# A change to a kernel

A Trainium2 kernel in Tile. Each change is traced through the code before it is run; then its result is given, and at the end why.

## The inputs

From the reference program:

~~~python
D_MODEL = 1024
BATCH = 1
SEQ = 2048
DEPTH = 1
CTX_LEN = 256
GRID_W = 64
RET_HEADS = 4
RET_DK = 128
RET_DV = 128
RET_CHUNK = 128
RET_W = RET_HEADS * RET_DV
RET_SCALE = RET_DK ** -0.5
ATT_HEADS = 8
ATT_KV_HEADS = 2
ATT_GROUP = ATT_HEADS // ATT_KV_HEADS
ATT_HD = 64
ATT_W = ATT_HEADS * ATT_HD
ATT_SCALE = ATT_HD ** -0.5
Q_BLOCK = 128
MIX_W = RET_W + ATT_W
D_FF = 4 * D_MODEL
ROPE_BASE = 10000.0
EPS = 1e-6
RQ_OFF = 0
RK_OFF = RQ_OFF + RET_HEADS * RET_DK
RV_OFF = RK_OFF + RET_HEADS * RET_DK
RG_OFF = RV_OFF + RET_W
AQ_OFF = RG_OFF + RET_W
AK_OFF = AQ_OFF + ATT_W
AV_OFF = AK_OFF + ATT_KV_HEADS * ATT_HD
D_IN = AV_OFF + ATT_KV_HEADS * ATT_HD
SPLIT_IDX = [RK_OFF, RV_OFF, RG_OFF, AQ_OFF, AK_OFF, AV_OFF]
kernel_name = "hybrid_retention_gqa_dit_layer"
_drawn_inputs = setup_inputs
def setup_inputs(seed: int = 0) -> dict:
    key = jax.random.key(seed)
    ks = jax.random.split(key, 17)
    f32 = jnp.float32
    nrm = lambda k, shape, s: jax.random.normal(k, shape, f32) * s
    base_rate = -(5.0 + jnp.arange(RET_HEADS, dtype=f32)) * np.float32(np.log(2.0))
    return {
        "x": nrm(ks[0], (BATCH, SEQ, D_MODEL), 1.0),
        "c": nrm(ks[1], (BATCH, D_MODEL), 1.0),
        "ctx": nrm(ks[2], (BATCH, CTX_LEN, D_MODEL), 1.0),
        "c_ctx": nrm(ks[3], (D_MODEL,), 1.0),
        "w_mod": nrm(ks[4], (DEPTH, D_MODEL, 6 * D_MODEL), 0.01),
        "b_mod": nrm(ks[5], (DEPTH, 6 * D_MODEL), 0.02),
        "norm1_g": 1.0 + nrm(ks[6], (DEPTH, D_MODEL), 0.02),
        "norm2_g": 1.0 + nrm(ks[7], (DEPTH, D_MODEL), 0.02),
        "w_in": nrm(ks[8], (DEPTH, D_MODEL, D_IN), D_MODEL ** -0.5),
        "w_out": nrm(ks[9], (DEPTH, MIX_W, D_MODEL), MIX_W ** -0.5),
        "ret_log_rate": base_rate[None, None, :] + nrm(ks[10], (DEPTH, 2, RET_HEADS), 0.05),
        "ret_gn_g": 1.0 + nrm(ks[11], (DEPTH, RET_W), 0.02),
        "q_norm_g": 1.0 + nrm(ks[12], (DEPTH, ATT_HD), 0.02),
        "k_norm_g": 1.0 + nrm(ks[13], (DEPTH, ATT_HD), 0.02),
        "w_ff1": nrm(ks[14], (DEPTH, D_MODEL, D_FF), D_MODEL ** -0.5),
        "w_ff2": nrm(ks[15], (DEPTH, D_FF, D_MODEL), D_FF ** -0.5),
        "final_norm_g": 1.0 + nrm(ks[16], (D_MODEL,), 0.02),
    }
def setup_inputs(seed=0):
    import zlib
    import numpy as np
    out = dict(_drawn_inputs(seed))
    spreads = {}
    factors = {'ctx': 4.538,
     'c_ctx': 7.475,
     'norm1_g': 8.0,
     'norm2_g': 8.0,
     'ret_gn_g': 8.0,
     'q_norm_g': 8.0,
     'k_norm_g': 8.0,
     'final_norm_g': 2.86}
    for name, (base, spread) in spreads.items():
        noise = np.random.default_rng([zlib.crc32(name.encode()), seed]).standard_normal(out[name].shape)
        drawn = base * np.exp(spread * noise) if base else spread * noise
        out[name] = jnp.asarray(drawn.astype(out[name].dtype))
    for name, factor in factors.items():
        out[name] = (out[name] * factor).astype(out[name].dtype)
    return out
~~~

## The kernel

This version passes the check below. Parts that the changes do not touch are left out, as marked.

~~~python
import math
from contextlib import ExitStack
import numpy as np
import concourse.bass as bass
import concourse.tile as tile
from concourse import mybir
from concourse._compat import with_exitstack
from concourse.masks import make_identity
F32 = mybir.dt.float32
F32R = mybir.dt.float32r
F16 = mybir.dt.float16
BF16 = mybir.dt.bfloat16
# ... lines 13 to 16 left out
PSUM = bass.MemoryType.PSUM
DRAM = bass.MemoryType.DRAM
P = 128
D = 1024
KT = D // P
SEQ = 2048
# ... lines 23 to 28 left out
HD = 64
# ... lines 30 to 35 left out
C_RQ, C_RK, C_RV, C_RG, C_AQ, C_AKV = 0, 512, 1024, 1536, 2048, 2560
# ... lines 37 to 41 left out
def layer_kernel(ctx: ExitStack, tc: tile.TileContext, a: dict, out: bass.AP):
    nc = tc.nc
    mm = nc.tensor.matmul
    const = ctx.enter_context(tc.tile_pool(name="const", bufs=1, reuse_waits="tile"))
    dram = ctx.enter_context(tc.tile_pool(name="dram", bufs=1, space=DRAM))
    ident = const.tile([P, P], F32, name="ident")
    make_identity(nc, ident)
    def split(hi, lo, src, eng=None):
        nc.scalar.activation(hi, src, AF.Copy)
        (eng or nc.vector).tensor_tensor(lo, src, f32(hi), op=ALU.subtract)
    def rsqrt(pool, src, n, scale, tag):
        v, y, z = (pool.tile([P, 8], F32, name=f"r{x}_{tag}", tag=f"r{x}")[:, :n] for x in "vyz")
        nc.vector.tensor_scalar(v, src, scale, EPS, op0=ALU.mult, op1=ALU.add)
        nc.vector.tensor_single_scalar(y.bitcast(I32), v.bitcast(I32), 1, op=ALU.arith_shift_right)
        nc.vector.tensor_scalar(
            y.bitcast(I32), y.bitcast(I32), -1.0, float(0x5F3759DF), op0=ALU.mult, op1=ALU.add
        )
        for _ in range(3):
            nc.vector.tensor_mul(z, y, y)
            nc.vector.scalar_tensor_tensor(z, z, -0.5, v, op0=ALU.mult, op1=ALU.mult)
            nc.vector.scalar_tensor_tensor(y, z, 1.5, y, op0=ALU.add, op1=ALU.mult)
# ... lines 63 to 70 left out
    kt_d = scratch("kt", NT, [P, 512])
# ... lines 72 to 75 left out
    h2_d = scratch("h2", NT, [P, KT, P])
    x1_d = scratch("x1", NT, [P, D])
    gate_d = [dram.tile([D], F32, name=f"gate{r}", tag=f"gate{r}") for r in range(2)]
    a1 = const.tile([P, 2, KT], F32, name="a1")
    s1 = const.tile([P, 2, KT], F32, name="s1")
    a2 = const.tile([P, KT], F32, name="a2")
    s2 = const.tile([P, KT], F32, name="s2")
    keep = ctx.enter_context(ExitStack())
    kp = keep.enter_context(tc.tile_pool(name="kp", bufs=1, reuse_waits="tile"))
# ... lines 85 to 90 left out
    class Group:
        def __init__(self, n, t, g):
            self.n, self.t, self.g = n, t, g
            self.p, self.hi, self.lo, self.s, self.m = {}, {}, {}, {}, {}
        def load(self, pool=None, tag="q32", bufs=1):
            self.q = (pool or qp).tile([P, 2, 4, P], F32, name="q32", tag=tag, bufs=bufs)
            for e in range(2):
                src = aq_d[self.t][64 * e : 64 * e + 64, :, 2 * self.g : 2 * self.g + 2]
                q = self.q.rearrange("p x (j e) t -> p x j e t", e=2)
                nc.sync.dma_start(q[:64, :, :, e], src)
                nc.sync.dma_start(q[64:, 0, :, e], src[:, 0])
        def convert(self, pool=None, tag="qr", bufs=3):
            self.qr = (pool or qp).tile([P, 2, 4, P], F32R, name="qr", tag=tag, bufs=bufs)
# ... lines 104 to 108 left out
        def piece(self, i, pool=None, tag="mp"):
            m = self.m[i] = (pool or psS).tile([P, 512], F32, name="mp", tag=tag)
            h, r = i // 9 * 2, i % 9
            if r < 8:
                k = ks[:, self.g, r % 4 * 512 : (r % 4 + 1) * 512]
                mm(m, self.qr[:, 0, h + r // 4], k, start=True, stop=True)
            else:
                for e in range(2):
                    k = ks[:, self.g, 2048:]
                    mm(m[:, 256 * e : 256 * e + 256], self.qr[:, 0, h + e], k, start=True, stop=True)
        def maximum(self, i):
            h, r = i // 9, i % 9
            m = self.m.pop(i)
            if r < 8:
                src, dst = m, self.nm[:, h, r // 4, r % 4 : r % 4 + 1]
            else:
                src, dst = m.rearrange("p (e k) -> p e k", e=2), self.nm[:, h, :, 4]
            nc.vector.tensor_reduce(dst, src, axis=AX.X, op=ALU.max, negate=True)
# ... lines 127 to 131 left out
        def turn(self):
            self.m = psS.tile([P, 4, P], F32, name="mp", tag="mp")
            for h in range(4):
                nc.tensor.transpose(self.m[:, h], self.mt[:, h], ident)
        def rows(self):
# ... lines 137 to 139 left out
        def scores(self, kt):
            ps = self.s[kt] = psS.tile([P, 512], F32, name="st", tag="st")
            k = slice(kt * P, (kt + 1) * P)
            q = self.qr.rearrange("p x h t -> p x (h t)")
            mm(ps, ks[:, self.g, k], q[:, 0], start=True, stop=False)
            mm(ps, ks2[:, self.g, k], q[:, 1], start=False, stop=True)
        def exp(self, kt):
            if kt % 2 == 0:
                self.p[kt // 2] = pp.tile([P, 2, 512], F32, name="p32", tag="p32")
            nc.scalar.activation(self.p[kt // 2][:, kt % 2], self.s.pop(kt), AF.Exp, bias=shift)
# ... lines 150 to 152 left out
        def low(self, j, i=None):
# ... lines 154 to 156 left out
            if i is None:
# ... lines 158 to 160 left out
        def values(self, j):
            if j == 0:
                self.o = [psV.tile([P, 2, VW], F32, name=f"o{b}", tag=f"o{b}") for b in range(2)]
                for o in self.o:
                    mm(o, zeros, wv[:, 0, :2, :VW], start=True, stop=False)
            hi, lo = self.hi.pop(j), self.lo.pop(j)
            for i in range(2):
                v = wv[:, self.g, 2 * j + i]
                for h in range(4):
                    o = self.o[h // 2][:, h % 2]
                    c = slice(h * P, (h + 1) * P)
                    last = 2 * j + i == NK - 1 and h % 2 == 1
                    mm(o[:, : HD + 1], lo[:, i, c], v[:, : HD + 1], start=False, stop=False)
                    mm(o, hi[:, i, c], v[:, :VW], start=False, stop=last)
        def evacuate(self):
            self.so = op.tile([P, 4, VW], F32, name="so", tag="so")
            nc.scalar.activation(self.so[:, :2], self.o[0], AF.Copy)
            nc.scalar.activation(self.so[:, 2:], self.o[1], AF.Copy)
        def invert(self):
            self.r = sm.tile([P, 4], F32, name="r", tag="r")
            nc.vector.reciprocal(self.r, self.so[:, :, HD])
            nc.vector.tensor_scalar_mul(self.r, self.r, inv)
        def combine(self, ats=None):
            if ats is None:
                at = self.at = op.tile([P, 4, HD], F32, name="at", tag="at")
            else:
                if self.g == 0:
                    ats[self.t] = room_tile(SLOTS["ma"])
                at = ats[self.t][:, 4 * HD * self.g : 4 * HD * (self.g + 1)]
                at = at.rearrange("p (h d) -> p h d", h=4)
            nc.gpsimd.tensor_tensor(at, self.so[:, :, :HD], self.so[:, :, HD + 1 :], op=ALU.add)
            nc.gpsimd.tensor_tensor(at, at, bc(self.r.unsqueeze(2), [P, 4, HD]), op=ALU.mult)
        def store(self):
            dst = att_d[self.t][:, 4 * HD * self.g : 4 * HD * (self.g + 1)]
            nc.sync.dma_start(dst, self.at.rearrange("p h d -> p (h d)"))
    order = [(t, g) for t in range(NT - 1, -1, -1) for g in range(2)]
    groups = [Group(n, *o) for n, o in enumerate(order)]
    with ExitStack() as st:
        xp = st.enter_context(tc.tile_pool(name="xp", bufs=4, reuse_waits="tile"))
        tp = st.enter_context(tc.tile_pool(name="tp", bufs=2, reuse_waits="tile"))
        hp = st.enter_context(tc.tile_pool(name="hp", bufs=6, reuse_waits="tile"))
        wp = st.enter_context(tc.tile_pool(name="wp", bufs=6, reuse_waits="tile"))
        sg = st.enter_context(tc.tile_pool(name="sg", bufs=3, reuse_waits="tile"))
        op = st.enter_context(tc.tile_pool(name="op", bufs=2, reuse_waits="tile"))
        sm = st.enter_context(tc.tile_pool(name="sm", bufs=3, reuse_waits="tile"))
        one = st.enter_context(tc.tile_pool(name="one", bufs=1, reuse_waits="tile"))
        psM = st.enter_context(tc.tile_pool(name="psM", bufs=1, space=PSUM, reuse_waits="tile"))
        psT = st.enter_context(tc.tile_pool(name="psT", bufs=2, space=PSUM, reuse_waits="tile"))
        psO = st.enter_context(tc.tile_pool(name="psO", bufs=5, space=PSUM, reuse_waits="tile"))
        cc = one.tile([P, KT, 2], F32, name="cc")
        nc.sync.dma_start(cc, a["cc"])
        nc.scalar.activation(cc, cc, AF.Silu)
        cst = one.tile([P, KT, 2, 16], F32, name="cst")
        nc.vector.tensor_copy(cst, bc(cc.unsqueeze(3), [P, KT, 2, 16]))
        n1 = one.tile([P, KT], F32, name="n1")
        n2 = one.tile([P, KT], F32, name="n2")
        nc.sync.dma_start(n1, a["n1"])
        nc.sync.dma_start(n2, a["n2"])
        def columns(b, n):
            ps = psT.tile([P, 4, P], F32, name="psx", tag="psx")
# ... lines 221 to 248 stand in the diff
                nc.vector.scalar_tensor_tensor(a1[:, c, f], ps[:, :, 1, c], 1.0, n1[:, f], op0=ALU.add, op1=ALU.mult)
        def store_gate(b, i, r):
            for j in range(2):
                row = b[32 * (i + j) : 32 * (i + j) + 1, :]
                nc.scalar.dma_start(gate_d[r][j * 512 : (j + 1) * 512].unsqueeze(0), row)
        GROUPS = [[("c", 0), ("c", 1)] + [("l", i) for i in range(4)]]
        GROUPS += [[("l", i) for i in range(4, 10)], [("l", i) for i in range(10, 16)]]
        def load_x(tiles):
            res = []
            k = len(tiles)
            ss = sm.tile([P, k], F32, name="ss", tag=f"ss{k}", bufs=2)
            def load(n, kind, i):
                x = xp.tile([P, D], F32, name=f"x_{kind}{i}", tag="x", bufs=6)
                src = a["ctx"] if kind == "c" else a["x"]
                nc.sync.dma_start(x, src[0, i * P : (i + 1) * P, :])
                junk = tp.tile([P, D], BF16, name="junk", tag="junk", bufs=1)
                nc.scalar.activation(junk, x, AF.Square, accum_out=ss[:, n : n + 1])
                res.append(x)
                if n == k - 1:
                    r = rsqrt(sm, ss, k, 1.0 / D, "x")
                    for m, x in enumerate(res):
                        nc.vector.tensor_scalar_mul(x, x, r[:, m : m + 1])
            return [lambda n=n, t=t: load(n, *t) for n, t in enumerate(tiles)], res
        def new_h(tiles):
            hs = []
            for kind, i in tiles:
                hi = hp.tile([P, KT, P], F32R, name=f"hi_{kind}{i}", tag="hhi")
                lo = hp.tile([P, KT, P], F32R, name=f"lo_{kind}{i}", tag="hlo")
                hs.append((hi, lo))
            return hs
        def half_h(kind, x, hi, lo, q):
            c = 1 if kind == "c" else 0
            f = slice(4 * q, 4 * q + 4)
            ps = psT.tile([P, 4, P], F32, name="psx", tag="psx")
            for k in range(4):
                nc.tensor.transpose(ps[:, k, :], x[:, (4 * q + k) * P : (4 * q + k + 1) * P], ident)
            t = tp.tile([P, 4, P], F32, name="t", tag="t")
            nc.vector.tensor_tensor(t, ps, bc(a1[:, c, f].unsqueeze(2), [P, 4, P]), op=ALU.mult)
            nc.gpsimd.tensor_tensor(t, t, bc(s1[:, c, f].unsqueeze(2), [P, 4, P]), op=ALU.add)
            split(hi[:, f], lo[:, f], t)
        def make_h(tiles, xs):
            hs = new_h(tiles)
            for (kind, _), x, h in zip(tiles, xs, hs):
                for q in range(2):
                    half_h(kind, x, *h, q)
            return hs
        def load_w(col, width, ks=range(0, KT, 2)):
            res = []
            for k in ks:
                w = sg.tile([P, 2, 512], F32, name="wst", tag="wst", bufs=4)
                src = a["w_in"][0, k * P : (k + 2) * P, col : col + width]
                nc.sync.dma_start(w[:, :, :width], src.rearrange("(k p) n -> p k n", p=P))
                hi = wp.tile([P, 2, 512], F32R, name="whi", tag="whi")
                lo = wp.tile([P, 2, 512], F32R, name="wlo", tag="wlo")
                split(hi[:, :, :width], lo[:, :, :width], w[:, :, :width])
                res.append((hi, lo))
            return res
        g2 = one.tile([P, 2, 2, HD], F32, name="g2")
        nc.scalar.dma_start(g2.rearrange("p a b c -> p (a b c)"), a["qkg"].partition_broadcast(P))
        gnb = one.tile([P, 512], F32, name="gnb")
        nc.scalar.dma_start(gnb, a["ret_gn_g"][0].partition_broadcast(P))
        def rope(dst, x, c, s, h, d, add_eng):
# ... lines 311 to 322 left out
            add_eng.tensor_tensor(dst, v1, v2, op=ALU.add)
        def head_norm(x, ps, h, tag):
            sq = tp.tile([P, 512], F32, name="sq", tag="junk", bufs=1)
# ... lines 326 to 328 left out
            nc.vector.tensor_reduce(ss, v.rearrange("p (h d) -> p h d", h=h), axis=AX.X, op=ALU.add)
            return rsqrt(sm, ss, h, 1.0 / HD, tag)
        def att_tables(i):
            b = op.tile([P, 2, HD], F32, name="atb", tag="atb")
            nc.scalar.dma_start(b, a["att_cs"][i * P : (i + 1) * P])
            t = op.tile([P, 2, 2, HD], F32, name="att", tag="att")
# ... lines 335 to 337 left out
            b = op.tile([P, 2, P], F32, name="rtb", tag="rtb")
# ... lines 339 to 341 left out
        def post(col, kind, i, ps):
            row = i if kind == "c" else i + NC
            if col == C_RQ or col == C_RK:
                x = op.tile([P, 512], F32, name="xs", tag="xs")
                nc.scalar.activation(x, ps, AF.Copy, scale=RSC if col == C_RK else 1.0)
                if kind == "c":
# ... lines 348 to 360 left out
                if col == C_RK:
                    nc.sync.dma_start(rk_d[row], y)
                def turn(y=y, dst=qt_d[i] if col == C_RQ else kt_d[i]):
                    pt = psT.tile([P, 4, P], F32, name="psx", tag="psx")
                    for h in range(H):
                        nc.tensor.transpose(pt[:, h], y[:, h * P : (h + 1) * P], ident)
                    z = op.tile([P, 4, P], F32, name="zs", tag="xs")
                    nc.scalar.activation(z, pt, AF.Copy)
                    nc.sync.dma_start(dst.rearrange("p (h t) -> p h t", h=H), z)
                later.append(turn)
            elif col == C_RV:
                x = op.tile([P, 512], F32, name="xs", tag="xs")
                nc.scalar.activation(x, ps, AF.Copy)
                nc.sync.dma_start(rv_d[row], x)
            elif col == C_RG:
                x = op.tile([P, 512], F32, name="xs", tag="xs")
# ... lines 377 to 380 left out
            elif col == C_AQ:
                x = op.tile([P, 512], F32, name="xs", tag="xs")
# ... lines 383 to 390 left out
                def turn(y=y):
                    pt = psT.tile([P, 4, P], F32, name="psx", tag="psx")
                    for j in range(4):
                        nc.tensor.transpose(pt[:, j], y[:, j * P : (j + 1) * P], ident)
# ... lines 395 to 400 left out
                later.append(turn)
            else:
                x = op.tile([P, 512], F32, name="xs", tag="xs")
# ... lines 404 to 409 left out
                if kind == "c":
# ... lines 411 to 418 left out
                def turn(kn=kn):
                    pt = psT.tile([P, 4, P], F32, name="psx", tag="psx")
                    for g in range(2):
                        nc.tensor.transpose(pt[:, g], kn[:, g].rearrange("p a b -> p (a b)"), ident)
                    nc.vector.tensor_copy(ks[:, :, row * P : (row + 1) * P], pt[:, :2])
                later.append(turn)
        def value_parts():
            x = {}
            def load():
                nc.vector.memset(wv[:, :, :, HD : HD + 1], 1.0)
                for i in range(3):
                    x[i] = xp.tile([P, 2, 6, HD], F32, name="vn", tag="x", bufs=6)
                    nc.sync.dma_start(x[i], av_d[:, :, 6 * i : 6 * i + 6])
            def greatest():
                w = xp.tile([P, P + 8], F32, name="vma", tag="x", bufs=6)
# ... lines 434 to 441 left out
                nc.sync.dma_start(x["m"], vm_d.partition_broadcast(P))
# ... lines 443 to 455 left out
            return [load, greatest, scale] + [lambda i=i: parts(i) for i in range(3)]
        def decay_tables():
            x = {}
            def load():
                x["rel"] = xp.tile([P, 4, P], F32, name="rel", tag="x", bufs=6)
                nc.sync.dma_start(x["rel"], a["rel"])
                w = x["w"] = xp.tile([P, D], F32, name="dw", tag="x", bufs=6)
                nc.sync.dma_start(w[:, :8], a["ret_log_rate"][0].rearrange("a b -> (a b)").partition_broadcast(P))
                nc.sync.dma_start(w[:, 8:10], a["pos"])
            def rates():
# ... lines 466 to 469 left out
                nc.vector.tensor_scalar(w1, u, -1.0, 1.0, op0=ALU.mult, op1=ALU.add)
                nc.scalar.activation(ln, w1, AF.Ln)
                nc.vector.tensor_scalar(z, u, -1.0, 2.0, op0=ALU.mult, op1=ALU.add)
# ... lines 473 to 475 left out
                nc.vector.tensor_scalar(lg, zz, 1.0 / 17, 1.0 / 15, op0=ALU.mult, op1=ALU.add)
# ... lines 477 to 479 left out
                nc.vector.tensor_mul(lg, lg, z)
                nc.vector.tensor_scalar_mul(lg, lg, -2.0)
                nc.vector.tensor_single_scalar(big, u, 0.5, op=ALU.is_gt)
                nc.vector.tensor_tensor(ln, ln, lg, op=ALU.subtract)
                nc.vector.tensor_mul(ln, ln, big)
                nc.vector.tensor_tensor(lg, lg, ln, op=ALU.add)
            def tables(h):
                rel, lg = x["rel"], x["lg"]
                tmp = x["w"][:, 128 * (h + 1) : 128 * (h + 2)]
                nc.vector.tensor_scalar_mul(tmp, rel[:, 0], lg[:, h : h + 1])
                nc.vector.scalar_tensor_tensor(
                    tmp, rel[:, 1], lg[:, 4 + h : 5 + h], tmp, op0=ALU.mult, op1=ALU.add
                )
                nc.scalar.activation(dT[:, h], tmp, AF.Exp)
                nc.vector.tensor_tensor(dT[:, h], dT[:, h], ident, op=ALU.add)
                nc.scalar.activation(tf[:, h], rel[:, 2], AF.Exp, scale=lg[:, h : h + 1])
                nc.scalar.activation(tb[:, h], rel[:, 3], AF.Exp, scale=lg[:, 4 + h : 5 + h])
            def rest():
                lg, pos = x["lg"], x["w"][:, 8:10]
                nc.scalar.activation(kd[:, 0], lg[:, 0:4], AF.Exp, scale=pos[:, 0:1])
                nc.scalar.activation(kd[:, 1], lg[:, 4:8], AF.Exp, scale=pos[:, 1:2])
                nc.scalar.activation(cd.rearrange("p a b -> p (a b)"), lg, AF.Exp, scale=128.0)
            return [load, rates] + [lambda h=h: tables(h) for h in range(4)] + [rest]
        def first_maximum():
            g = groups[0]
            g.load(xp, "x", 6)
            yield
            g.convert(xp, "x", 6)
            g.convert_low()
            g.minima(kp)
            yield
            for i in range(NK):
                g.piece(i, psM, "mps")
                g.maximum(i)
                yield
        CHUNKS = [(C_AKV, 256), (C_AQ, 512), (C_RK, 512), (C_RV, 512), (C_RQ, 512), (C_RG, 512)]
        PLAN = [CHUNKS] * 3
        def products(ps, h, w, width, ks):
            hi, lo = h
            for k in ks:
                wh, wl = (x[:, k % 2, :width] for x in w[k // 2])
# ... lines 521 to 544 stand in the diff
        for n, (g, c) in enumerate(todo):
            if (g, c) == (2, 1):
                spare += value_parts()
            if (g, c) == (2, 2):
                spare += decay_tables()
            col, width = PLAN[g][c]
            last = c == len(PLAN[g]) - 1
            more = g + 1 < len(GROUPS)
            w_next = None
            if n + 1 < len(todo):
                w_next = load_w(*PLAN[todo[n + 1][0]][todo[n + 1][1]])
            if more and (c == len(PLAN[g]) - 2):
                loads, xs = load_x(GROUPS[g + 1])
                for load in loads:
                    load()
            nxt = []
            for m, (kind, i) in enumerate(GROUPS[g]):
                if not (kind == "c" and col in (C_RQ, C_RG, C_AQ)):
                    ps = begun.pop(m, None) if n == 0 else None
                    if ps is None:
                        ps = psO.tile([P, 512], F32, name="pso", tag="pso")
                        products(ps, hs[m], w, width, range(4))
                    if beside:
                        next(beside, None)
                    products(ps, hs[m], w, width, range(4, KT))
                    todo_ = later[:]
                    later.clear()
                    post(col, kind, i, ps)
                    for fn in todo_:
                        fn()
                    if spare:
                        spare.pop(0)()
                    if (g, c, m) == (2, 2, 0):
                        beside = first_maximum()
                if last and more:
                    nxt += make_h(GROUPS[g + 1][m : m + 1], xs[m : m + 1])
            w = w_next
            if last and more:
                hs = nxt
            if (g, c) in ((0, 1), (0, 2)):
                b = modulation([4 * c, 4 * c + 1, 4 * c + 2, 4 * c + 3])
                ps = columns(b, 4)
# ... lines 587 to 589 left out
                else:
                    store_gate(b, 2, 1)
                    nc.vector.scalar_tensor_tensor(
# ... lines 593 to 596 left out
                        op0=ALU.add,
# ... lines 598 to 601 left out
    def pool(stack, name, bufs=1, **kw):
        return stack.enter_context(tc.tile_pool(name=name, bufs=bufs, reuse_waits="tile", **kw))
# ... lines 604 to 610 left out
    xp = pool(side, "wx", 2, side="right")
# ... lines 612 to 615 left out
    nc.vector.tensor_tensor(unit, ident[:, 64:65], ident[:, 96:97], op=ALU.add)
# ... lines 617 to 623 left out
    def more_keys(g, i):
        s = slice(i * 768, (i + 1) * 768)
# ... lines 626 to 630 left out
    def on(k, phase, fn, *args):
        events.setdefault((k, phase), []).append((fn, args))
    def run(k, phase):
        for fn, args in events.pop((k, phase), ()):
            fn(*args)
    chain, settled = [], set()
    def link():
        if chain:
            chain.pop(0)()
# ... lines 640 to 642 left out
    def rsqrt_chain(src, n, scale, tag, chain=chain):
        v, y, z = (sm.tile([P, n], F32, name=f"c{x}_{tag}", tag=f"c{x}_{tag}") for x in "vyz")
        yi, stt = y.bitcast(I32), nc.vector.scalar_tensor_tensor
        chain.append(lambda: nc.vector.tensor_scalar(v, src, scale, EPS, op0=ALU.mult, op1=ALU.add))
        chain.append(lambda: nc.vector.tensor_single_scalar(yi, v.bitcast(I32), 1, op=ALU.arith_shift_right))
        chain.append(
            lambda: nc.vector.tensor_scalar(yi, yi, -1.0, float(0x5F3759DF), op0=ALU.mult, op1=ALU.add)
        )
        for _ in range(3):
            chain.append(lambda: nc.vector.tensor_mul(z, y, y))
            chain.append(lambda: stt(z, z, -0.5, v, op0=ALU.mult, op1=ALU.mult))
            chain.append(lambda: stt(y, z, 1.5, y, op0=ALU.add, op1=ALU.mult))
# ... lines 655 to 657 left out
    def attention():
        for n, g in enumerate(groups):
            k = NK * n
            if n > 0:
                on(k - 14, "dma", g.load)
# ... lines 663 to 668 left out
            else:
                on(k + NK, "begin", g.load)
# ... lines 671 to 674 left out
            on(k + NK + 2, "cast", g.rows)
# ... lines 676 to 697 left out
    RF = 9
# ... lines 699 to 703 left out
    def room_tile(tag, dtype=F32, shape=(P, 512)):
        return rp.tile(list(shape), dtype, name=tag, tag=tag, bufs=BUFS.get(tag, 1))
    def retention(k0):
        x = {}
        def take(c, *what):
            for w in what:
                src = {"qt": qt_d, "kt": kt_d, "gate": rg_d, "rk": rk_d, "rv": rv_d}[w][c]
                t = x[w, c] = room_tile("o" + w, shape=(P, 4, P))
                nc.sync.dma_start(t.rearrange("p h d -> p (h d)"), src)
# ... lines 713 to 718 left out
        def product(c, b, hs):
            if 0 in hs:
                x["ps", c] = bank(b)
            for h in hs:
                mm(x["ps", c][:, h], x["kw", c][:, h], x["rv", c][:, h], start=True, stop=True)
        def update(d, c, old, to, tag, hs):
            if 0 in hs:
                x[to] = room_tile(tag, shape=(P, 4, P))
            t, ps = x[to], x["ps", c]
            if old is None:
                nc.scalar.activation(t[:, hs[0] : hs[0] + 2], ps[:, hs[0] : hs[0] + 2], AF.Copy)
                return
            for h in hs:
                nc.vector.scalar_tensor_tensor(
                    t[:, h], x[old][:, h], cd[:, d, h : h + 1], ps[:, h], op0=ALU.mult, op1=ALU.add
# ... lines 734 to 736 left out
        def score(c, hs):
            if 0 in hs:
                x["ps", c] = bank(0)
            for h in hs:
                mm(x["ps", c][:, h], x["kt", c][:, h], x["qt", c][:, h], start=True, stop=True)
        def mask(c):
            nc.vector.tensor_tensor(new("at", c), x.pop(("ps", c)), dT, op=ALU.mult)
        def head(c, h):
# ... lines 745 to 747 left out
            mm(ps[:, h], x["qf", c][:, h], x["f", c][:, h], start=True, stop=False)
            mm(ps[:, h], x["qb", c][:, h], x["b", c][:, h], start=False, stop=False)
            mm(ps[:, h], x["at", c][:, h], x["rv", c + NC][:, h], start=False, stop=True)
        def ocopy(c):
            nc.scalar.activation(new("o", c), x.pop(("po", c)), AF.Copy)
        def stats(c, hs):
            if 0 in hs:
                x["st", c] = sm.tile([P, 4, 6], F32, name="bn", tag="bn")
                x["mv", c] = sm.tile([P, 4, 2], F32, name="mv", tag="mv")
            for h in hs:
                nc.vector.bn_stats(x["st", c][:, h], x["o", c][:, h])
            for h in hs:
                nc.vector.bn_aggr(x["mv", c][:, h], x["st", c][:, h])
        def root(c):
# ... lines 762 to 764 left out
            chain.append(
                lambda: nc.vector.scalar_tensor_tensor(mr, mv[:, :, 0], -1.0, r, op0=ALU.mult, op1=ALU.mult)
            )
            chain.append(lambda: settled.add(("gn", c)))
# ... lines 769 to 779 left out
        for n, (d, c) in enumerate(todo):
# ... lines 781 to 783 left out
            on(k, "pe", product, c, n % 2, (0, 1))
            on(k + 1, "pe", product, c, n % 2, (2, 3))
# ... lines 786 to 792 left out
        for n in range(NT):
            c, k = NT - 1 - n, k0 + RF * n
            on(k - 10, "dma", take, c, "qt", "kt")
# ... lines 796 to 802 left out
            if c > 0:
                on(k - 1, "late", weigh, 1, c + NC)
                on(k + 3, "pe", product, c + NC, 0, (0, 1))
                on(k + 4, "pe", product, c + NC, 0, (2, 3))
# ... lines 807 to 819 left out
    def rest_steps(n):
        for _ in range(min(n, len(rest))):
            fn, *args = rest.pop(0)
# ... lines 823 to 825 left out
    def output_weights(k0):
        w_ = {}
        def gates():
            for n in range(2):
                w_["g1", n] = xp.tile([P, 512], F32, name="g1b", tag="u")
                nc.sync.dma_start(w_["g1", n], gate_d[0][n * 512 : (n + 1) * 512].partition_broadcast(P))
        def fetch(k, n):
            w = xp.tile([P, 2, 512], F32, name="wos", tag="xr")
            src = a["w_out"][0, k * P : (k + 2) * P, n * 512 : (n + 1) * 512]
            nc.sync.dma_start(w, src.rearrange("(k p) n -> p k n", p=P))
            w_[k, n], w_[k + 1, n] = w[:, 0], w[:, 1]
        def gate(k, n):
            nc.gpsimd.tensor_tensor(w_[k, n], w_[k, n], w_["g1", n], op=ALU.mult)
        def part(k, n, i, tag):
            x = room_tile(tag, F32R)
            wo.setdefault((k, n), []).append(x)
# ... lines 842 to 847 left out
        at = [RF * (2 * i + 1) + 11 for i in range(7)]
        at += [RF * 15 + i for i in (-5, -2, 3, 5, 7, 11, 13, 15, 17)]
        on(k0, "dma", gates)
        for i in range(2 * KT):
            k, n = i % KT, i // KT
            if i % 2 == 0:
                on(k0 + (at[i - 3] + 3 if i > 3 else 0), "dma", fetch, k, n)
            j = k0 + at[i]
# ... lines 856 to 859 left out
    def output_tile(t, k, direct, first, last):
        y = {}
        def fetch(w, src):
            y[w] = room_tile(SLOTS["m" + w])
            nc.sync.dma_start(y[w], src[t])
# ... lines 865 to 867 left out
        def transpose(w):
            if w == "a" and direct:
                y["a"] = ats.pop(t)
            y["ps"] = bank(1)
            for q in range(4):
                nc.tensor.transpose(y["ps"][:, q], y[w][:, q * P : (q + 1) * P], ident)
# ... lines 874 to 879 left out
                nc.vector.tensor_tensor(y[w, 1], y["ps"], f32(y[w, 0]), op=ALU.subtract)
        def product(n, k):
            if k == 0:
                y["acc", n] = bank(n if last else 0, (P, 512))
            w = "ra"[k // 4]
            hi, lo = y[w, 0][:, k % 4], y[w, 1][:, k % 4]
            wh, wl = wo[k, n]
            mm(y["acc", n], hi, wh, start=k == 0, stop=False)
            mm(y["acc", n], hi, wl, start=False, stop=False)
            mm(y["acc", n], lo, wh, start=False, stop=k == KT - 1)
        def add(n):
            c = slice(n * 512, (n + 1) * 512)
            nc.vector.tensor_tensor(y["x"][:, c], y["acc", n], y["x"][:, c], op=ALU.add)
        def square(n):
            if n == 0:
                y["ss"] = sm.tile([P, 2], F32, name="ss", tag="ss")
            c = slice(n * 512, (n + 1) * 512)
# ... lines 897 to 900 left out
        def root():
            ss = y["ss"]
            chain.append(lambda: nc.vector.tensor_tensor(ss[:, :1], ss[:, :1], ss[:, 1:], op=ALU.add))
            y["r"] = rsqrt_chain(ss[:, :1], 1, 1.0 / D, "f")
            chain.append(lambda: settled.add(("f", t)))
# ... lines 906 to 908 left out
        def transpose_x(q):
            y["ps"] = bank(1)
            for i in range(4):
                nc.tensor.transpose(y["ps"][:, i], y["x"][:, (4 * q + i) * P : (4 * q + i + 1) * P], ident)
        def modulate(q):
            s = slice(4 * q, 4 * q + 4)
            u = y["u", q] = xp.tile([P, 4, P], F32, name="u", tag="u")
            nc.vector.tensor_tensor(u, y["ps"], bc(a2[:, s].unsqueeze(2), [P, 4, P]), op=ALU.mult)
        def shift_(q):
            s = slice(4 * q, 4 * q + 4)
            u = y["u", q]
            nc.gpsimd.tensor_tensor(u, u, bc(s2[:, s].unsqueeze(2), [P, 4, P]), op=ALU.add)
        def store_h(q):
            nc.sync.dma_start(h2_d[t][:, 4 * q : 4 * q + 4], y["u", q])
        on(k - 14, "dma", fetch, "r", ret_d)
# ... lines 924 to 926 left out
        if not direct:
            on(k - 8, "dma", fetch, "a", att_d)
# ... lines 929 to 935 left out
        for j, at in enumerate(places):
            on(k + at, "pe", product, j // 8, j % 8)
        on(k + places[7] + 1 + (not last), "early", add, 0)
        on(k + places[7] + 2 + (not last), "cast", square, 0)
        k += places[15] + 1
        on(k, "early", add, 1)
# ... lines 942 to 945 left out
        if last:
            for q in range(2):
                rest.extend([(f, q) for f in (transpose_x, modulate, shift_, store_h)])
            return k, k + 6
        for q in range(2):
            at = k + 6 + 4 * q
            on(at, "pe", transpose_x, q)
            on(at + 1, "early", modulate, q)
            on(at + 1, "late", shift_, q)
            on(at + 2, "dma", store_h, q)
        return k, at + 3
# ... lines 957 to 962 left out
    for n, t in enumerate(range(NT - 1, -1, -1)):
# ... lines 964 to 968 left out
    FB = 256
# ... lines 970 to 984 left out
    def open_late():
# ... lines 986 to 993 left out
        one = pool(late_ff, "f1", 1, side="right")
        ff["g2"] = one.tile([P, D], F32, name="g2b")
        nc.sync.dma_start(ff["g2"], gate_d[1].partition_broadcast(P))
        ff["fg"] = one.tile([P, D], F32, name="fgb")
        nc.sync.dma_start(ff["fg"], a["final_norm_g"].partition_broadcast(P))
# ... lines 999 to 1007 left out
    def fetch_piece():
# ... lines 1009 to 1013 left out
        if m == 1:
            src = a["w_ff1"][0, 2 * i * P : (2 * i + 2) * P, f0 : f0 + FB]
            nc.sync.dma_start(w.rearrange("p (k n) -> p k n", k=2), src.rearrange("(k p) n -> p k n", p=P))
        else:
            c = slice(n[0] * 512, (n[0] + 1) * 512)
            nc.sync.dma_start(w, a["w_ff2"][0, f0 + i * P : f0 + (i + 1) * P, c])
        fetched.append(w)
    def make_piece(ahead=2):
# ... lines 1022 to 1027 left out
        made.append(None)
# ... lines 1029 to 1033 left out
        else:
            if n[0] == 0:
                w2[b, i] = [ff["w2"].tile([P, D], F32R, name=f"w2{x}", tag=f"w2{x}") for x in ("hi", "lo")]
            c = slice(n[0] * 512, (n[0] + 1) * 512)
# ... lines 1038 to 1040 left out
    def new_h():
        ff["hs"] = [
            [ff["h"].tile([P, KT, 512], F32R, name=f"h2{x}", tag=f"h2{x}{tg}") for x in ("hi", "lo")]
            for tg in range(2)
        ]
# ... lines 1046 to 1048 left out
    def make_h(i, eng=None):
        j, q = i // 2, i % 2
        hi, lo = (x[:, 4 * q : 4 * q + 4, j % 4 * P : (j % 4 + 1) * P] for x in ff["hs"][j // 4])
        split(hi, lo, ff.pop(("u", i)), eng or (nc.vector if i % 2 else nc.gpsimd))
# ... lines 1053 to 1055 left out
    def up_part(b, f, tg, k):
        if k == 0:
            pu[f, tg] = ff["ps1"].tile([P, 512], F32, name="pu", tag="pu")
        ps = pu[f, tg]
        whi, wlo = (x[:, k % 2, f * P : (f + 1) * P] for x in w1[b, k // 2])
        hi, lo = (x[:, k] for x in ff["hs"][tg])
        mm(ps, whi, hi, start=k == 0, stop=False)
        mm(ps, whi, lo, start=False, stop=False)
        mm(ps, wlo, hi, start=False, stop=k == KT - 1)
    def up_out(f, tg):
        r = ff["r"].tile([P, 512], F32, name="r", tag="r")
        nc.scalar.activation(r, pu.pop((f, tg)), AF.Relu)
# ... lines 1068 to 1070 left out
    def down(b, m, n, acc):
        c = slice(n * 512, (n + 1) * 512)
        ps = ff["ps2"][(2 * m + n) // 2 % len(ff["ps2"])].tile([P, 512], F32, name="pd", tag="pd")
        for f in range(NF):
            uh, ul = (x[:, m % 4 * P : (m % 4 + 1) * P] for x in us[f, m // 4])
            wh, wl = (x[:, c] for x in w2[b, f])
            mm(ps, uh, wh, start=f == 0, stop=False)
            mm(ps, uh, wl, start=False, stop=False)
            mm(ps, ul, wh, start=False, stop=f == NF - 1)
        nc.vector.tensor_tensor(acc[:, c], ps, acc[:, c], op=ALU.add)
# ... lines 1081 to 1087 left out
    def finish(t, acc, r, spread=False, c=slice(0, D)):
# ... lines 1089 to 1096 left out
    def prelude(k0, k1):
        on(k0, "begin", open_early)
        on(k0, "begin", new_h)
# ... lines 1100 to 1106 left out
        for n, job in enumerate(jobs):
# ... lines 1108 to 1118 left out
        for i, t in enumerate(halves[0]):
            on(k1 + (5, 6, 7, 16, 18, 20, 22, 24)[i], "dma", lambda t=t: accs.append(load_acc(t)))
        for i, (f, tg) in enumerate(UP):
            k = k0 + 14 + 8 * i
            for kt in range(KT):
                on(k + kt, "pe", up_part, 0, f, tg, kt)
# ... lines 1125 to 1133 left out
    with tc.manual_schedule():
# ... lines 1135 to 1140 left out
        def roots(ss, ms):
            steps = []
            r = rsqrt_chain(ss[:, ms[0] : ms[-1] + 1], len(ms), 1.0 / D, f"e{len(ms)}", steps)
            rest.extend((step,) for step in steps)
            return {m: r[:, i : i + 1] for i, m in enumerate(ms)}
        def ending(ss, ms):
            r = roots(ss, ms)
            def fetch(m):
                accs[m] = load_acc(halves[1][m])
            for i in range(len(ms) + 3):
                if i < len(ms):
                    rest.extend((step,) for step in finish(halves[0][ms[i]], accs[ms[i]], r[ms[i]]))
                if i >= 3:
                    rest.append((fetch, ms[i - 3]))
        def last_ending(ss, m):
            if m == NM - 1:
                nc.vector.tensor_tensor(ss[:, m : m + 1], ss[:, m : m + 1], ss[:, m + 1 :], op=ALU.add)
            ms = {2: range(3), 4: (3, 4), 7: (5, 6, 7)}[m]
            r = roots(ss, ms)
            how = [(i, i == 4, slice(0, D)) for i in ms]
            if m == NM - 1:
                c = slice(0, D // 2), slice(D // 2, D)
# ... lines 1163 to 1165 left out
            rest.extend((step,) for steps in zip(*steps) for step in steps)
        for b in range(2 * NB):
# ... lines 1168 to 1172 left out
            if final:
                jobs.insert(3 + 2 * 3, jobs.pop(3))
            for i, (what, *at) in enumerate(jobs):
                if what == "up":
                    for kt in range(KT):
                        up_part(b, *at, kt)
# ... lines 1179 to 1182 left out
                    up_out(*at)
                    if turn and i == 3:
                        new_h()
# ... lines 1186 to 1188 left out
                m, n = at
# ... lines 1190 to 1210 left out
            if b == 0:
                banks.close()
                ff["ps2"].append(pool(late_ff, "fp3", 2, space=PSUM))
        rest_steps(len(rest))
def _constants():
# ... lines 1216 to 1223 left out
    col = np.tile(np.arange(64, dtype=f), SEQ // 64)
    af = freqs(16)
    ang = np.concatenate([row[:, None] * af, col[:, None] * af], 1).astype(f)
    c, s = np.cos(ang).astype(f), np.sin(ang).astype(f)
    att = np.stack([np.concatenate([c, c], 1), np.concatenate([-s, s], 1)], 1)
    j, i = np.meshgrid(np.arange(P), np.arange(P), indexing="ij")
    one = np.ones((P, P))
    rel = np.stack([np.maximum(i - j, 0), np.maximum(j - i, 0), one * (i + 1), one * (P - i)], 1).astype(f)
    pos = np.stack([P - 1 - np.arange(P), np.arange(P)], 1).astype(f)
    return {"ret_cs": ret, "att_cs": att, "rel": rel, "pos": pos}
def kernel(**inputs):
# ... lines 1235 to 1237 left out
    def cols(v):
        return np.ascontiguousarray(v.reshape(KT, P).T)
# ... lines 1240 to 1248 left out
    for k in ("w_mod", "b_mod", "w_in", "w_out", "ret_log_rate", "ret_gn_g", "w_ff1", "w_ff2", "final_norm_g"):
# ... lines 1250 to 1253 left out
    aps = {
        k: nc.dram_tensor(f"in_{k}", v.shape, mybir.dt.from_np(v.dtype), kind="ExternalInput").ap()
        for k, v in arrays.items()
    }
    out = nc.dram_tensor("out_0", (1, SEQ, D), F32, kind="ExternalOutput").ap()
# ... lines 1259 to 1262 left out
~~~

## The check

Each version is built for the chip and then run in the instruction-level simulator with its race detector on. The run must end, and the outputs must be finite and agree with the reference within bounds. A version can fail by a data race, a semaphore race, a deadlock, NaN or inf, wrong values, a read of memory that it has not written, or a refusal by the build. The simulator fills memory that was never written with NaN and refuses most reads of bytes that still belong to an earlier tile. Tile gives a tile its slot at its first write; tiles of one tag take their slots in the order in which the code first writes them, while other ready work may be reordered; a deadlock over slots is found when the kernel is built.

## Change 1, to the kernel above

~~~diff
--- before.py
+++ after.py
@@ -221,28 +221,37 @@
             for j in range(4):
                 nc.tensor.transpose(ps[:, j, : 32 * n], b[: 32 * n, j * P : (j + 1) * P], ident[: 32 * n, : 32 * n])
             return ps[:, :, : 32 * n].rearrange("p j (i c r) -> p j i c r", i=n, c=2)[:, :, :, :, 0]
-        def modulation(blocks, beside=()):
-            n = len(blocks)
-            b = one.tile([P, 512], F32, name="mb", tag="mb")
-            ps = psM.tile([P, 512], F32, name="mps", tag="mps")
-            for i, j in enumerate(blocks):
-                src = a["b_mod"][0, j * 512 : (j + 1) * 512]
-                nc.scalar.dma_start(b[32 * i : 32 * i + 32, :], src.partition_broadcast(32))
+        class Modulation:
+            def __init__(self, blocks, pool, tag):
+                self.blocks, self.w = blocks, []
+                self.b = one.tile([P, 512], F32, name="mb", tag="mb")
+                self.ps = pool.tile([P, 512], F32, name="mps", tag=tag)
+                for i, j in enumerate(blocks):
+                    src = a["b_mod"][0, j * 512 : (j + 1) * 512]
+                    nc.scalar.dma_start(self.b[32 * i : 32 * i + 32, :], src.partition_broadcast(32))
+            def load(self, kt, i=0):
+                w = sg.tile([P, 2, 512], F32, name="wst", tag="wst", bufs=4)
+                rows = a["w_mod"][0, kt * P : (kt + 1) * P].rearrange("p (j n) -> p j n", n=512)
+                j = self.blocks
+                nc.sync.dma_start(w, rows[:, j[i] : j[i + 1] + 1 : j[i + 1] - j[i]])
+                self.w.append(w)
+            def product(self, kt, i=0):
+                w, c = self.w.pop(0), cst[:, kt].rearrange("p a b -> p (a b)")
+                for j in range(2):
+                    q = slice(32 * (i + j), 32 * (i + j) + 32)
+                    mm(self.ps[q], c, w[:, j], start=kt == 0, stop=kt == KT - 1)
+            def end(self):
+                q = slice(0, 32 * len(self.blocks))
+                nc.vector.tensor_tensor(self.b[q], self.ps[q], self.b[q], op=ALU.add)
+                return self.b
+        def modulation(blocks):
+            m = Modulation(blocks, psM, "mps")
             for kt in range(KT):
-                rows = a["w_mod"][0, kt * P : (kt + 1) * P].rearrange("p (j n) -> p j n", n=512)
-                for i in range(0, n, 2):
-                    w = sg.tile([P, 2, 512], F32, name="wst", tag="wst", bufs=4)
-                    nc.sync.dma_start(w, rows[:, blocks[i] : blocks[i + 1] + 1 : blocks[i + 1] - blocks[i]])
-                    for j in range(2):
-                        q = 32 * (i + j)
-                        c = cst[:, kt].rearrange("p a b -> p (a b)")
-                        mm(ps[q : q + 32, :], c, w[:, j], start=kt == 0, stop=kt == KT - 1)
-                if kt < len(beside):
-                    beside[kt]()
-            nc.vector.tensor_tensor(b[: 32 * n], ps[: 32 * n], b[: 32 * n], op=ALU.add)
-            return b
-        def first_modulation(q, beside):
-            ps = columns(modulation([q, 2 + q], beside), 2)
+                for i in range(0, len(blocks), 2):
+                    m.load(kt, i)
+                    m.product(kt, i)
+            return m.end()
+        def shift_and_scale(q, ps):
             f = slice(4 * q, 4 * q + 4)
             for c in range(2):
                 nc.vector.tensor_copy(s1[:, c, f], ps[:, :, 0, c])
@@ -521,24 +530,53 @@
                 mm(ps[:, :width], hi[:, k], wh, start=k == 0, stop=False)
                 mm(ps[:, :width], hi[:, k], wl, start=False, stop=False)
                 mm(ps[:, :width], lo[:, k], wh, start=False, stop=k == KT - 1)
-        G = GROUPS[0]
-        loads, xs = load_x(G[:3])
-        first_modulation(0, [lambda: None] + loads)
-        loads, more_xs = load_x(G[3:])
-        w = []
-        loads += [lambda k=k: w.extend(load_w(*CHUNKS[0], (k,))) for k in (0, 2)]
-        first_modulation(1, loads)
-        w += load_w(*CHUNKS[0], range(4, KT, 2))
-        xs += more_xs
-        hs = new_h(G)
-        begun = {}
-        for m, (kind, i) in enumerate(G):
-            half_h(kind, xs[m], *hs[m], 0)
-            if m < 4:
+        def start():
+            G, col = GROUPS[0], CHUNKS[0]
+            mods = [Modulation([0, 2], psM, "mps")]
+            loads, xs = load_x(G[:3])
+            more_loads, more_xs = load_x(G[3:])
+            loads += more_loads
+            hs, w, begun = new_h(G), [], {}
+            def tile_of(m):
+                return (xs + more_xs)[m]
+            def half(m, q):
+                half_h(G[m][0], tile_of(m), *hs[m], q)
+            def first_products(m):
                 begun[m] = psO.tile([P, 512], F32, name="pso", tag="pso")
-                products(begun[m], hs[m], w, CHUNKS[0][1], range(4))
-        for m, (kind, i) in enumerate(G):
-            half_h(kind, xs[m], *hs[m], 1)
+                products(begun[m], hs[m], w, col[1], range(4))
+            x_after = {2: 0, 4: 1, 6: 2, 8: 3, 9: 4, 10: 5}
+            w_after = {11: 0, 12: 2, 14: 4, 15: 6}
+            def fetch(n):
+                if n < 2 * KT:
+                    if n == KT:
+                        mods.append(Modulation([1, 3], psO, "pso"))
+                    mods[n // KT].load(n % KT)
+                if n in x_after:
+                    loads[x_after[n]]()
+                if n in w_after:
+                    w.extend(load_w(*col, (w_after[n],)))
+            beside = {9: lambda: half(0, 0), 10: lambda: half(1, 0), 11: lambda: half(2, 0)}
+            for n in range(3):
+                fetch(n)
+            for n in range(2 * KT):
+                fetch(n + 3)
+                mods[n // KT].product(n % KT)
+                if n == KT - 1:
+                    rows = mods[0].end()
+                if n == KT:
+                    shift_and_scale(0, columns(rows, 2))
+                if 9 <= n < 15:
+                    half(n - 9, 0)
+                if n >= 13:
+                    first_products(n - 13)
+            rows = mods[1].end()
+            first_products(3)
+            shift_and_scale(1, columns(rows, 2))
+            for m in range(len(G)):
+                half(m, 1)
+            return hs, w, begun
+        with tc.manual_schedule():
+            hs, w, begun = start()
         todo = [(g, c) for g in range(len(GROUPS)) for c in range(len(PLAN[g]))]
         spare = []
         beside = None
~~~

### Trace

1. The diff, hunk by hunk.
   - Hunk 1 replaces `modulation(blocks, beside)` with a class `Modulation`. It touches tile `mb` in pool `one`, a PSUM tile from a pool passed in, `wst` tiles in `sg` (bufs=4), bias DMAs on the ACT queue and weight DMAs on the SP queue. `first_modulation` becomes `shift_and_scale`, which only consumes a finished PSUM view.
   - Hunk 2 replaces the opening sequence with `start()`, traced under `tc.manual_schedule()`. It interleaves modulation 0 (blocks 0, 2; psM), modulation 1 (blocks 1, 3; psO), six x loads, four weight pieces, six first-half `half_h` calls and four `first_products`.

2. Shapes and operands. `product` writes `self.ps[q]` with q = 32(i+j) to +32, for i=0 and j=0,1: partitions 0-31 and 32-63, 512 fp32 columns, one bank. The stationary operand `cst[:, kt]` flattened is 128 x 32. `load` slices `rows[:, j[0]:j[1]+1:j[1]-j[0]]`: for [0,2] this is 0:3:2, two blocks; for [1,3] it is 1:4:2, two blocks. `end` adds PSUM and SBUF on partitions 0-63 on VectorE, with one PSUM input, which the Trainium skill's PSUM page permits. The two column tiles are separate quadrants, so each `start` clears only its own bits. These operands are legal.

3. psO slots: five. Modulation 1 takes one, first written by `product(8)`; `begun[0..3]` take four, at trips 13, 14, 15 and after the loop. Five in all, so none of these needs a release. `mps` from psM is held only by modulation 0 here. No wait arises.

4. x slots: tag `x` has bufs=6 and six x tiles are loaded. `tile_of(m)` indexes `xs + more_xs`; each list is filled by its own closures. `half(0,0)` runs at n=9, when loads 0 to 5 have been traced (fetch(10) is at n=7). No index is missing. The dict `beside` inside `start` is never called and has no effect.

5. Do the weights exist when `first_products` reads them? `w_after` traces pieces 0, 2, 4, 6 in fetch(11), fetch(12), fetch(14), fetch(15), that is at n=8, 9, 11, 12. `first_products(0)` runs at n=13 and reads w[0] and w[1]. They are present. `hs[0]` first half was written at n=9. Closed.

6. `wst` slots. The order of first writes is loads 0 to 11, W0, load 12, W2, load 13, load 14, W4, load 15, W6. At n=8, W0 is the fifth tile after loads 8 to 11, so its SP DMA needs `product(8)` to release load 8. Is that circular? On PE, `product(8)` follows `product(7)` and needs load 8, already ahead of W0 on SP. W2 in turn needs at worst `product(10)`. Before that on PE stand `product(9)` and the transposes of `half(0,0)`, which take a second `psx` slot and a normalised x, neither behind W2. W6 needs at worst `product(13)`; `half(3,0)` before it needs the `psx` of `half(1,0)`, released by a DVE multiply traced at n=10, ahead of W6's subtract at n=12. With order kept per engine, this chain alone closes.

7. `mb` slots. `one` is opened with bufs=1 and `self.b = one.tile([P, 512], F32, name="mb", tag="mb")` gives no bufs of its own. So there is one slot for two Modulation objects. The second is built in fetch(8) by `mods.append(Modulation([1, 3], psO, "pso"))`; fetch(8) runs at n=5. Its constructor writes the tile at once with `nc.scalar.dma_start(self.b[32 * i : 32 * i + 32, :], ...)`. At n=5 the first `mb` is still to be used: `mods[0].end()` reads and writes it at n=7, and `columns(rows, 2)` transposes it on PE at n=8. The bias DMA must therefore wait for the PE transposes of n=8.

8. Where is that wait held? The Trainium skill's DMA page states that DMA engines do not wait on semaphores and that the wait is on the issuing sequencer before dispatch. The issuer is ACT, so later ACT instructions stand behind it: first `loads[3]` in the same fetch(8), whose `nc.scalar.activation(junk, x, AF.Square, accum_out=ss[...])` is traced after the bias DMAs, then `loads[4]` at n=6 and `loads[5]` at n=7.

9. Does the release depend on any of those? Follow DVE at n=7. `fetch(10)` comes first in the trip and calls `loads[5]`, the last of three in `more_loads`, so `n == k - 1` holds and `rsqrt(sm, ss, k, 1.0 / D, "x")` is traced. Its first instruction, `nc.vector.tensor_scalar(v, src, ...)`, reads all three columns of the second `ss`, written by the three ACT squares of step 8. Only after that come `product(7)` and `rows = mods[0].end()`, a DVE add.

10. Put together, each engine in code order:
    - ACT: second bias DMA waits for the single `mb` slot; squares of x3, x4, x5 follow it.
    - DVE: second-group rsqrt waits for those squares; `mods[0].end()` follows it.
    - PE: at n=8 `columns` waits for `mods[0].end()`.
    - The `mb` slot is released only after those `columns` transposes.

    This is a closed ring: ACT on PE, PE on DVE, DVE on ACT.

11. Could reordering break the ring? The old opening stood outside `manual_schedule`, where ready work such as `end()` could pass rsqrt or the squares pass the bias DMA, and `first_modulation(1, ...)` was written after the first had been consumed. The new code puts `start()` under `with tc.manual_schedule():`, as the later hand-ordered part is, so the written order per engine is the expected order. How that mode is implemented is not printed; a mode keeping one global order would stop at the same `mb` write, and already W0 in step 6 would stop such a mode.

12. Remaining places. `shift_and_scale(0, ...)` at n=8 precedes `half(0,0)` at n=9, which reads a1 and s1 for f 0 to 3; `shift_and_scale(1, ...)` precedes the second halves. `hs` allocates six `hhi` and six `hlo`, matching bufs=6; `whi`/`wlo` take four of six. No further fault appears there.

13. Weighing: values, shapes and PSUM groups look sound. The one fault is the single `mb` slot, claimed at n=5 on the ACT queue while its release at n=8 depends on ACT work queued behind it. The ring does not depend on timing, only on written order being kept. The forecast is a deadlock, most likely met when the build resolves slots; the residual doubt is how strictly the manual schedule holds the order.

Verdict before the run: it deadlocks (chance of passing: 12 in 100).

### Result

The version deadlocked.

~~~text
DeadlockException: Deadlock detected!
Tile rtb_1581 (needed by I-1582, InstDMACopy from kernel.py::348) is waiting for a slot of tag 'rtb' (without tag= or offset=, a tile's tag is its name) of pool 'op' (bufs=2); all of that tag's slots are held by rtb_1499, rtb_1536.
Tile atb_1076 (needed by I-1077, InstDMACopy from kernel.py::342) is waiting for a slot of tag 'atb' (without tag= or offset=, a tile's tag is its name) of pool 'op' (bufs=2); all of that tag's slots are held by atb_921, atb_987.
Tile att_923 (needed by I-924, InstTensorTensor from kernel.py::344) is waiting for a slot of tag 'att' (without tag= or offset=, a tile's tag is its name) of pool 'op' (bufs=2); all of that tag's slots are held by att_804, att_857.
Tile mb_370 (needed by I-372, InstDMACopy from kernel.py::231) is waiting for a slot of tag 'mb' (without tag= or offset=, a tile's tag is its name) of pool 'one' (bufs=1); all of that tag's slots are held by mb_296.
Tile x_l4_1948 (needed by I-1949, InstDMACopy from kernel.py::272) is waiting for a slot of tag 'x' of pool 'xp' (bufs=6); all of that tag's slots are held by x_c0_320, x_c1_330, x_l0_342, x_l1_376, x_l2_384, x_l3_392.
Tile wst_436 (needed by I-437, InstDMACopy from kernel.py::236) is waiting for a slot of tag 'wst' (without tag= or offset=, a tile's tag is its name) of pool 'sg' (bufs=4); all of that tag's slots are held by wst_382, wst_390, wst_417, wst_419.
If the tiles on a line above must be live at the same time, raise bufs= for their tag or give some of them another tag.
  line 1297, in kernel: with tile.TileContext(nc, schedule_with_timeline_sim=True) as tc:
~~~

## Trying a fix

Steps 7 to 10 found this ring: mb_370, first written by I-372 at kernel.py::231, waits for mb_296 in pool one with bufs=1. The rtb, atb, att, x_l4 and wst_436 lines look like work stalled behind it. The second bias load must follow the first tile's transposes.

~~~diff
--- before.py
+++ after.py
@@ -225,7 +225,8 @@
             def __init__(self, blocks, pool, tag):
                 self.blocks, self.w = blocks, []
+                self.ps = pool.tile([P, 512], F32, name="mps", tag=tag)
+            def bias(self):
                 self.b = one.tile([P, 512], F32, name="mb", tag="mb")
-                self.ps = pool.tile([P, 512], F32, name="mps", tag=tag)
-                for i, j in enumerate(blocks):
+                for i, j in enumerate(self.blocks):
                     src = a["b_mod"][0, j * 512 : (j + 1) * 512]
                     nc.scalar.dma_start(self.b[32 * i : 32 * i + 32, :], src.partition_broadcast(32))
@@ -247,4 +248,5 @@
         def modulation(blocks):
             m = Modulation(blocks, psM, "mps")
+            m.bias()
             for kt in range(KT):
                 for i in range(0, len(blocks), 2):
@@ -534,4 +536,5 @@
             G, col = GROUPS[0], CHUNKS[0]
             mods = [Modulation([0, 2], psM, "mps")]
+            mods[0].bias()
             loads, xs = load_x(G[:3])
             more_loads, more_xs = load_x(G[3:])
@@ -566,4 +569,5 @@
                 if n == KT:
                     shift_and_scale(0, columns(rows, 2))
+                    mods[1].bias()
                 if 9 <= n < 15:
                     half(n - 9, 0)
~~~

The second mb write now follows the squares of all six x tiles on ACT and the transposes of columns at n=8, so its wait points only backwards. mods[1].end() still finds its bias. No SBUF is added, unlike bufs=2, whose extra 2 KiB might not fit. The remaining risk is the wst order around W2 to W6 and whatever in the later, partly unprinted code the first deadlock hid. Chance of passing: 82 in 100.

The patched version passed the check.

The run confirms that the moved bias load opens the ring and that no second fault stops the check; the patched version was not run on a chip. "must follow the first tile's transposes" holds only while `mb` has one slot. The patch cures the fault by moving the second bias load from n=5 to n=8, behind the transposes that it had to wait for in any case. The `wst` worry did not come true.

## Why change 1 failed

The deciding rule comes from the code: `one` has bufs=1, so a second `mb` can be written only after the last reader of the first, and that reader may not depend on work queued behind the waiting write. The original opening used the same single slot, but consumed the first tile in `columns` before the second bias load was traced, and it stood outside `tc.manual_schedule()`.

On a chip. The build stops while the instructions are being ordered, so no program exists and nothing reaches a chip.

The trace in hindsight. Step 7 decided it, with steps 8 to 10 closing the ring; these hold. The message settles step 11's doubt, which rested on an unprinted mode: `x_l2_384`, `x_l3_392` and `wst_419` hold slots although they are traced after `mb_370`, so one global order was not kept. It also bears out step 6: `wst_419`, likely W0, has a slot, so load 8 had likely been released and that chain did not block first. The patched version passes with the `wst` order unchanged. The trace named no second fault, and the run showed none.

To carry over. When code is interleaved by hand under `tc.manual_schedule()`, check each tag that has more tiles than slots: find the first write of a tile that must reuse a slot, the queue that issues it, and whether the last use of the tile it replaces depends on work behind that write on that queue.
